# A change to a kernel

A Trainium2 kernel in Tile. Each change is traced through the code before it is run; then its result is given, and at the end why.

## The inputs

From the reference program:

~~~python
D_MODEL = 1024
BATCH = 1
SEQ = 1024
DEPTH = 1
CHUNK = 64
HEAD_DIM = 64
RW_WIDTH = 512
FX_WIDTH = 512
RW_HEADS = RW_WIDTH // HEAD_DIM
FX_HEADS = FX_WIDTH // HEAD_DIM
MIX_WIDTH = RW_WIDTH + FX_WIDTH
RW_DECAY_LORA = 32
RW_AAA_LORA = 32
RW_GATE_LORA = 96
RW_COLS = 3 * RW_WIDTH + RW_DECAY_LORA + RW_AAA_LORA + RW_GATE_LORA
FX_COLS = 4 * FX_WIDTH + FX_HEADS
IN_COLS = RW_COLS + FX_COLS
RW_SPLITS = [RW_WIDTH, 2 * RW_WIDTH, 3 * RW_WIDTH, 3 * RW_WIDTH + RW_DECAY_LORA,
             3 * RW_WIDTH + RW_DECAY_LORA + RW_AAA_LORA]
FX_SPLITS = [FX_WIDTH, 2 * FX_WIDTH, 3 * FX_WIDTH, 4 * FX_WIDTH]
RW_GN_EPS = 64e-5
QK_EPS = 1e-6
LN_EPS = 1e-5
Q_BLOCK = 128
N_EXPERTS = 32
TOP_K = 4
EXPERT_FF = D_MODEL
SWIGLU_ALPHA = 1.702
SWIGLU_LIMIT = 7.0
MOE_BLOCK = 128
DEEPNORM_ALPHA = (2 * DEPTH) ** 0.25
DEEPNORM_BETA = (8 * DEPTH) ** -0.25
kernel_name = 'hybrid_rwkv7_fox_moe_encoder'
~~~

The reference program's inputs, by name, type and shape:

~~~text
x: float32 [1, 1024, 1024]
ln_in_w: float32 [1024]
ln_in_b: float32 [1024]
w_in: float32 [1, 1024, 3752]
rw_mu: float32 [1, 1696]
rw_w0: float32 [1, 512]
rw_w2: float32 [1, 32, 512]
rw_a0: float32 [1, 512]
rw_a2: float32 [1, 32, 512]
rw_g2: float32 [1, 96, 512]
rw_k_k: float32 [1, 512]
rw_k_a: float32 [1, 512]
rw_r_k: float32 [1, 8, 64]
rw_gn_w: float32 [1, 512]
rw_gn_b: float32 [1, 512]
fx_b_f: float32 [1, 8]
fx_q_norm: float32 [1, 64]
fx_k_norm: float32 [1, 64]
w_o: float32 [1, 1024, 1024]
ln1_w: float32 [1, 1024]
ln1_b: float32 [1, 1024]
router_w: float32 [1, 1024, 32]
router_b: float32 [1, 32]
exp_w1: float32 [1, 32, 1024, 2048]
exp_b1: float32 [1, 32, 2048]
exp_w2: float32 [1, 32, 1024, 1024]
exp_b2: float32 [1, 32, 1024]
ln2_w: float32 [1, 1024]
ln2_b: float32 [1, 1024]
~~~

## The kernel

This version passes the check below. Parts that the changes do not touch are left out, as marked.

~~~python
import math
from contextlib import ExitStack
import concourse.bass as bass
import concourse.tile as tile
from concourse import mybir
from concourse._compat import with_exitstack
FT = mybir.dt.float32
FR = mybir.dt.float32r
BF = mybir.dt.bfloat16
I32 = mybir.dt.int32
U32 = mybir.dt.uint32
AF = mybir.ActivationFunctionType
OP = mybir.AluOpType
AX = mybir.AxisListType
PS = bass.MemoryType.PSUM
P = 128
S = 1024
D = 1024
KD = D // P
NT = S // P
# ... lines 21 to 23 left out
HD = 64
CW = math.exp(-0.5)
ALPHA = 2.0 ** 0.25
LN_EPS = 1e-5
# ... lines 28 to 31 left out
PKW = PK1 + 512
NE = 32
# ... lines 34 to 56 stand in the diff
        return bass.AP(tensor=ap.tensor, offset=ap.offset, ap=[[0, p], [1, n]])
    def f32(t):
        return t.bitcast(FT)
    const = ctx.enter_context(tc.tile_pool(name="const", bufs=1))
    dram = ctx.enter_context(tc.tile_pool(name="dram", bufs=1, space=bass.MemoryType.DRAM))
# ... lines 62 to 72 left out
    y_d = dram.tile([S, D], FT, name="y_d")
    c_d = dram.tile([8, S], FT, name="c_d")
    h1_d = dram.tile([S + CAP, D], FT, name="h1_d")
    u_d = dram.tile([S, D], FT, name="u_d")
    ya_d = dram.tile([S + CAP, D], FT, name="ya_d")
    tab_d = dram.tile([P, 2], FT, name="tab_d")
    tabi_d = dram.tile([P, 1], I32, name="tabi_d")
    pos_d = dram.tile([NE, P, NT], FT, name="pos_d")
    val_d = dram.tile([NE, P, NT, 8], BF, name="val_d")
    ji = const.tile([P, P], I32, name="ji")
    gp.iota(ji, pattern=[[1, P]], base=0, channel_multiplier=-1)
    ident = const.tile([P, P], FT, name="ident")
    ve.tensor_scalar(ident, ji, 0.0, None, op0=OP.is_equal)
# ... lines 86 to 100 left out
    stg = tc.tile_pool(name="stg", bufs=2)
    st = stg.__enter__()
    def load_w(src, ncols=256):
        raw = st.tile([P, KD, 256], FT, name="raw")
# ... lines 105 to 112 left out
    with tc.tile_pool(name="lnp", bufs=2, side="right") as lp:
        lw = lp.tile([P, D], FT, name="lw", bufs=1)
        lb = lp.tile([P, D], FT, name="lb", bufs=1)
# ... lines 116 to 125 left out
                ps = pa.tile([P, 4, P], FT, name="tr", bufs=2)
# ... lines 127 to 146 left out
    rw_prep(tc, A, dict(locals()))
    fx_project(tc, A, dict(locals()))
    rp_.__exit__(None, None, None)
# ... lines 150 to 155 stand in the diff
    pf = psF.__enter__()
    rw_ = tc.tile_pool(name="rw", bufs=1, reuse_waits="tile")
    rw = rw_.__enter__()
    fx_ = tc.tile_pool(name="fx", bufs=1, side="right", reuse_waits="tile")
    fx = fx_.__enter__()
    yf = [fx.tile([P, NT, P], FT, name=f"yf{i}") for i in range(4)]
    rw_scan(tc, A, dict(locals()))
    pair = fox(tc, A, dict(locals()))
    for pr in range(3):
        for _ in pair(pr):
# ... lines 166 to 168 left out
    mo = ctx.enter_context(tc.tile_pool(name="mo", bufs=1, reuse_waits="tile"))
    vals = mo.tile([P, NE, NT, 8], BF, name="vals")
    posf = mo.tile([P, NE, NT], FT, name="posf")
# ... lines 172 to 195 stand in the diff
    ve = nc.vector
    a = pool.tile([P, n], FT, name="rq_a")
    r = pool.tile([P, n], FT, name="rq_r")
    t = pool.tile([P, n], FT, name="rq_t")
    ve.tensor_scalar(a, v, scale, eps, op0=OP.mult, op1=OP.add)
    ve.tensor_scalar(t.bitcast(I32), a.bitcast(I32), 1, None, op0=OP.logical_shift_right)
    ve.tensor_scalar(r.bitcast(I32), t.bitcast(I32), -1.0, 1597463007.0, op0=OP.mult, op1=OP.add)
    for _ in range(3):
# ... lines 204 to 206 left out
        ve.tensor_tensor(r, r, t, op=OP.mult)
    return r
def layer_norm2(nc, pool, x, w, b, name):
    ve = nc.vector
# ... lines 211 to 213 left out
    mv = pool.tile([P, 2], FT, name="ln_mv")
# ... lines 215 to 220 left out
    ve.tensor_tensor(h, h, w, op=OP.mult)
    nc.gpsimd.tensor_tensor(h, h, b, op=OP.add)
    return h
def layer_norm(nc, pool, x, w, b, name="h"):
    ve = nc.vector
    stt = pool.tile([P, 2, 6], FT, name="ln_st")
    ve.bn_stats(stt[:, 0], x[:, 0:512])
    ve.bn_stats(stt[:, 1], x[:, 512:1024])
    mv = pool.tile([P, 2], FT, name="ln_mv")
    ve.bn_aggr(mv, stt)
    rs = rsqrt(nc, pool, mv[:, 1:2], 1, 1.0, LN_EPS)
    h = pool.tile([P, D], FT, name=name)
    ve.tensor_scalar(h, x, mv[:, 0:1], rs, op0=OP.subtract, op1=OP.mult)
    ve.tensor_tensor(h, h, w, op=OP.mult)
    ve.tensor_tensor(h, h, b, op=OP.add)
    return h
def rw_project(tc, A, L):
    nc = tc.nc
    ve, ac, pe, gp, sp = nc.vector, nc.scalar, nc.tensor, nc.gpsimd, nc.sync
# ... lines 240 to 242 left out
    with ExitStack() as cx:
        ew = cx.enter_context(tc.tile_pool(name="ew", bufs=1, side="right"))
# ... lines 245 to 272 left out
        ac.activation(sgd, sgd, AF.Tanh, scale=0.5)
        ve.tensor_scalar(sgd, sgd, 0.5, 0.5, op0=OP.mult, op1=OP.add)
# ... lines 275 to 280 left out
        ac.activation(e, e, AF.Tanh, scale=0.5)
        ve.tensor_scalar(e, e, 0.5, 0.5, op0=OP.mult, op1=OP.add)
        ac.activation(e, e, AF.Ln)
        ve.scalar_tensor_tensor(e, z, 0.0, e, op0=OP.min, op1=OP.add)
        ve.memset(z, 1.0)
        ve.tensor_tensor_scan(z, z, e, 0.0, op0=OP.mult, op1=OP.add)
# ... lines 287 to 336 left out
            bh = ew.tile([P, S], FT, name="bh")
# ... lines 338 to 351 left out
        sp.dma_start(mub, bass.AP(tensor=A["mu_v"].tensor, offset=A["mu_v"].offset, ap=[[0, P], [1, 512]]))
# ... lines 353 to 371 left out
    ve, ac, gp, sp = nc.vector, nc.scalar, nc.gpsimd, nc.sync
    pa, load_w, ts_mm, fx_d, ssq, fp = (L[k] for k in ("pa", "load_w", "ts_mm", "fx_d", "ssq", "rp"))
# ... lines 374 to 384 left out
def rw_prep(tc, A, L):
    nc = tc.nc
    ve, ac, pe, gp, sp = nc.vector, nc.scalar, nc.tensor, nc.gpsimd, nc.sync
    pa, rw, ident, ji = (L[k] for k in ("pa", "rp", "ident", "ji"))
# ... lines 389 to 405 left out
    gp.affine_select(bm, bm, pattern=[[-16, 8], [0, 16]], compare_op=OP.is_ge, fill=0.0, base=0, channel_multiplier=1)
    gp.affine_select(bm, bm, pattern=[[16, 8], [0, 16]], compare_op=OP.is_ge, fill=0.0, base=15, channel_multiplier=-1)
# ... lines 408 to 429 left out
            ps = pa.tile(SH, FT, name="tr", bufs=2)
# ... lines 431 to 440 left out
    tr = rw.tile([P, 4, 16, 2, 16], FT, name="tri")
    gp.memset(tr, 0.0)
    tm = rw.tile([P, 4, 225], FT, name="trt")
    T, R = tr[:, :, :, 0], tr[:, :, :, 1]
    one = rw.tile([P, 64], FT, name="one")
# ... lines 446 to 459 left out
    for c in range(NCH):
# ... lines 461 to 478 left out
        T, R = t0[:, 0], t0[:, 1]
# ... lines 480 to 483 left out
        ve.tensor_tensor(t1, mm(R, W), T, op=OP.add)
        ve.tensor_tensor(r1, mm(W, R), R, op=OP.add)
        W = tl("wm")
        ac.copy(W, mm(M32, t1))
        ve.tensor_tensor(r2, mm(W, r1), r1, op=OP.add)
# ... lines 489 to 491 left out
    ve, ac, pe, gp, sp = nc.vector, nc.scalar, nc.tensor, nc.gpsimd, nc.sync
    pb, rw, wc, bon, bcast = (L[k] for k in ("pb", "rw", "wc", "bon", "bcast"))
    pk_d, vp_d, y_d, ar_d = (L[k] for k in ("pk_d", "vp_d", "y_d", "ar_d"))
# ... lines 495 to 502 left out
    vbd, xbd, st = zring("vbd", 3), zring("xbd", 2), zring("st", 2)
# ... lines 504 to 521 left out
        akt, bt, kt, arb, R = v(0), v(512), v(1024), v(1536, 64), v(PK1)
        s_old, s_new = st[c % 2], st[(c + 1) % 2]
        X = xbd[c % 2]
# ... lines 525 to 560 left out
        m = rw.tile([P, 8], FT, name="gm", bufs=2)
        ve.tensor_reduce(m, y3, axis=AX.X, op=OP.add)
        ve.tensor_scalar(m, m, 1.0 / HD, None, op0=OP.mult)
        ve.tensor_tensor(y3, y3, b3(m), op=OP.subtract)
# ... lines 565 to 567 left out
        ve.tensor_reduce(v, sq, axis=AX.X, op=OP.add)
        r = rsqrt(nc, rw, v, 8, 1.0 / HD, GN_EPS)
        ve.tensor_tensor(y3, y3, b3(r), op=OP.mult)
        ve.tensor_tensor(y, y, gnw, op=OP.mult)
# ... lines 572 to 575 left out
        gp.tensor_tensor(vt, vt, gnb, op=OP.add)
        ve.tensor_tensor(y, y, vt, op=OP.add)
        ps = pb.tile([P, 512], FT, name="us", bufs=2)
        pe.matmul(ps, sgd[:, n], g2, start=True, stop=True)
        ve.tensor_tensor(y, y, ps, op=OP.mult)
# ... lines 581 to 586 left out
def fox(tc, A, L):
    nc = tc.nc
    ve, ac, pe, gp, sp = nc.vector, nc.scalar, nc.tensor, nc.gpsimd, nc.sync
    f32, pa, const, ident, ji, fx, yf = (L[k] for k in ("f32", "pf", "const", "ident", "ji", "fx", "yf"))
# ... lines 591 to 597 left out
    ve.tensor_scalar(mkb, ji, 0.0, BIG, op0=OP.is_gt, op1=OP.mult)
# ... lines 599 to 603 left out
        sp.dma_start(cb, bass.AP(tensor=r.tensor, offset=r.offset, ap=[[0, P], [1, S]]))
        raw = fx.tile([P, NT, 4, HD], FT, name="qkvo", bufs=HB)
# ... lines 606 to 615 left out
            ps = pa.tile([P, 2, 2, P], FT, name="tr", bufs=2)
# ... lines 617 to 630 left out
        cb, raw, qh, ql, kt = head
# ... lines 632 to 650 left out
    def pair(pr):
        heads = [prepare(2 * pr + a) for a in range(2)]
        yo = yf[pr]
        for t in range(NT):
# ... lines 655 to 662 left out
                    ps = pa.tile([P, 4, P], FT, name="tr", bufs=2)
# ... lines 664 to 677 left out
            o2 = pa.tile([P, 2, HD], FT, name="tr", bufs=2)
# ... lines 679 to 681 left out
            yield t
    return pair
def post_mix(tc, A, L):
# ... lines 685 to 691 stand in the diff
        h = p3.tile([P, D], FR, name="woh", bufs=4)
        ac.copy(h, raw)
        l = p3.tile([P, D], FR, name="wol", bufs=4)
        ve.tensor_tensor(l, raw, f32(h), op=OP.subtract)
        return h, l
    def turn(src):
        ps = ps3.tile([P, 4, P], FT, name="tr")
# ... lines 699 to 703 left out
        ve.tensor_tensor(ml, ps, f32(mh), op=OP.subtract)
        return mh, ml
    def product(mh, ml, w, c):
        m = slice(512 * c, 512 * c + 512)
        ps = ps3.tile([P, 512], FT, name="mm")
        for k in range(4):
            pe.matmul(ps, mh[:, k], w[k][0][:, m], start=(k == 0), stop=False)
            pe.matmul(ps, mh[:, k], w[k][1][:, m], start=False, stop=False)
# ... lines 712 to 732 stand in the diff
    for t in range(NT):
        gp.memset(vals[:, :, t, 1], float(t))
    zr = p3.tile([P, D], FT, name="h", bufs=2)
# ... lines 736 to 739 left out
    def half():
        for t in range(NT):
# ... lines 742 to 748 left out
                q, ps = product(*m, wa, c)
                ve.scalar_tensor_tensor(h[:, q], h[:, q], ALPHA, ps, op0=OP.mult, op1=OP.add)
# ... lines 751 to 759 stand in the diff
    def rows(t):
        n = slice(t * P, (t + 1) * P)
        u = p3.tile([P, D], FT, name="u", tag="h", bufs=2)
# ... lines 763 to 767 left out
        h1 = layer_norm2(nc, p3, u, L["lw"], L["lb"], name="h1")
        sp.dma_start(h1_d[n, :], h1)
# ... lines 770 to 776 stand in the diff
            for j in range(4):
                pe.transpose(ps[:, j], h1[:, (4 * g + j) * P:(4 * g + j + 1) * P], ident)
            ac.copy(ht[:, 4 * g:4 * g + 4], ps)
        lp = ps3.tile([P, 4, NE], FT, name="sm")
# ... lines 781 to 790 left out
        nm = p3.tile([P, 1], FT, name="nm", bufs=2)
        ve.tensor_scalar(nm, mx[:, 0:1], -1.0, None, op0=OP.mult)
# ... lines 793 to 799 stand in the diff
            ve.tensor_reduce(mk, oh.rearrange("p k e -> p e k"), axis=AX.X, op=OP.add)
        pp = ps3.tile([P, NE], FT, name="sm")
        pe.matmul(pp, one, run, start=True, stop=False)
        pe.matmul(pp, tri, mk, start=False, stop=True)
        ve.reciprocal(sm, sm)
        ve.tensor_scalar(ev, ev, sm, None, op0=OP.mult)
        ve.tensor_tensor(oh, oh, ev[:, :, None].to_broadcast([P, 4, NE]), op=OP.mult)
        G = p3.tile([P, NE], FT, name="G", bufs=2)
# ... lines 808 to 811 left out
        ve.tensor_tensor(run, run, mk, op=OP.add)
        ve.tensor_scalar(vals[:, :, t, 6], posf[:, :, t], 255.0, None, op0=OP.min)
        g1 = p3.tile([P, NE], FT, name="g1", bufs=2)
        ve.tensor_copy(vals[:, :, t, 3], G)
# ... lines 816 to 825 stand in the diff
            ps = ps3.tile([P, 512], FT, name="sm")
# ... lines 827 to 881 stand in the diff
        ve.tensor_tensor(le, le, cap, op=OP.mult)
        ve.tensor_reduce(bx[:, 1:2], le, axis=AX.X, op=OP.add)
# ... lines 884 to 922 stand in the diff
            return pv, n
        def mark(pv, n, pos):
# ... lines 925 to 962 stand in the diff
            def piece(g):
                ps = pq.tile([P, 4, P], FT, name="tr")
# ... lines 965 to 970 left out
        def front(xg, xe):
            todo, (xh, xl) = turn(xg, "x")
            if xe is None:
                return todo, (xh, xl, None)
            xt = ep.tile([P, KD, CX], FT, name="xt", bufs=2)
            def piece():
                ps = pq.tile([P, KD, CX], FT, name="tr")
                for j in range(KD):
# ... lines 979 to 1005 stand in the diff
            for c, m in enumerate(cols):
                pe.matmul(ps[:, c], sel, bh[:, m], start=True, stop=False)
            def extra(k, raw):
                if px is None:
                    return
                if k == 0:
                    for c, m in enumerate(cols):
                        pe.matmul(px[32 * c:32 * c + 32], f32(sel[:, 0:CX]), f32(bh[:, m]), start=True, stop=False)
                for c, m in enumerate(cols):
# ... lines 1015 to 1028 stand in the diff
            ve.tensor_scalar(g, glu, LIMIT, None, op0=OP.min)
            ac.activation(sg, g, AF.Sigmoid, scale=SWI)
# ... lines 1031 to 1033 left out
        def act(ps, px):
            g, l, sg = (ep.tile([P, 4, 256], FT, name=n + "m") for n in "gls")
            turns, (ah, al) = turn(l.rearrange("p c f -> p (c f)"), "a")
            def half(i):
# ... lines 1038 to 1042 left out
            ax = ep.tile([P, 2, P], FT, name="ax", bufs=2)
            def extra():
                swiglu(px[:, 0:256], px[:, 256:512], gx, lx, sx)
            def piece():
                pt = pq.tile([P, 2, P], FT, name="tr")
                for j in range(2):
# ... lines 1049 to 1056 stand in the diff
                for c in range(2 if px is not None else 0):
                    for kk in range(2):
                        m = slice(1024 * kk + 512 * c, 1024 * kk + 512 * c + 512)
                        g = 2 * c + kk
# ... lines 1061 to 1067 stand in the diff
                        for c in range(2):
                            m = slice(1024 * kk + 512 * c, 1024 * kk + 512 * c + 512)
                            pe.matmul(po[:, c], x[:, k], w[:, m], start=(k == 0 and x is ah and w is h), stop=z)
# ... lines 1071 to 1077 stand in the diff
            gp.indirect_dma_start(out=ya_d, out_offset=bass.IndirectOffsetOnAxis(ap=idx[:, 0:1], axis=0), in_=o, in_offset=None, compute_op=OP.add)
            if px is None:
                return
            ox = ep.tile([CX, 2, 512], FT, name="ox")
            for c in range(2):
                q0, q1 = slice(64 * c, 64 * c + 32), slice(64 * c + 32, 64 * c + 64)
                tmp = ep.tile([CX, 512], FT, name="otm")
                ac.activation(tmp, px[q1], AF.Copy, scale=gate[q1, 1:2])
                ve.scalar_tensor_tensor(ox[:, c], px[q0], gate[0:32, 1:2], tmp, op0=OP.mult, op1=OP.add)
            gp.indirect_dma_start(out=ya_d, out_offset=bass.IndirectOffsetOnAxis(ap=idx[0:CX, 1:2], axis=0),
                                  in_=ox.rearrange("p c n -> p (c n)"), in_offset=None, compute_op=OP.add)
        w1 = lambda e: (lambda k: A["w1"][bass.ds(e, 1), k].rearrange("e p f -> (e p) f"))
        w2 = lambda e: (lambda b: A["w2"][bass.ds(e, 1), b].rearrange("e p f -> (e p) f"))
# ... lines 1091 to 1162 stand in the diff
            sp.dma_start(ei, L["tabi_d"][bass.ds(i, 1), :])
            row = L["tab_d"][bass.ds(i, 1), :]
# ... lines 1165 to 1167 left out
            pos = ep.tile([P, NT], FT, name="pos")
            sp.dma_start(pos, L["pos_d"][bass.ds(e, 1)].rearrange("e p t -> p (e t)"))
            val = ep.tile([P, NT, 8], BF, name="val")
            sp.dma_start(val, L["val_d"][bass.ds(e, 1)].rearrange("e p t c -> p (e t) c"))
# ... lines 1172 to 1182 stand in the diff
            run_all(parts + turns)
            down(KD, *a, gate, idx)
def final_norm(tc, A, L):
# ... lines 1186 to 1201 stand in the diff
    import numpy as np
# ... lines 1203 to 1242 left out
    with tile.TileContext(nc, schedule_with_timeline_sim=True) as tc:
# ... lines 1244 to 1246 left out
~~~

## The check

Each version is built for the chip and then run in the instruction-level simulator with its race detector on. The run must end, and the outputs must be finite and agree with the reference within bounds. A version can fail by a data race, a semaphore race, a deadlock, NaN or inf, wrong values, a read of memory that it has not written, or a refusal by the build. The simulator fills memory that was never written with NaN and refuses most reads of bytes that still belong to an earlier tile. Tile gives a tile its slot at its first write; tiles of one tag take their slots in the order in which the code first writes them, while other ready work may be reordered; a deadlock over slots is found when the kernel is built. The race detector takes semaphore waits and drains, with what follows from them, as order. Queue order serves between TensorE's matmuls and transposes, except in the row-tile case below; on another engine it does not order a compute instruction's write after an earlier compute instruction's read, whatever the distance. It also counts as data races, when nothing orders them, two engines on one PSUM bank and 32-partition quadrant, reads included; two matmuls from different row tiles of one tiling mode into one bank and quadrant; and two Pool instructions in which different Q7 cores both read or both write the same 16 partitions, the cores being counted from each operand's start partition. A wait on an engine's compute instruction covers its earlier compute instructions. Most reads of SBUF or PSUM bytes last written under another tensor's name are refused, padding included.

## Change 1, to the kernel above

~~~diff
--- before.py
+++ after.py
@@ -34,23 +34,29 @@
 FF = 1024
 CX = 32
 CAP = P + CX
-NH = 20
-XF = 5
-UT = (0, 1, 2)
-UB = 1
-DP = 0
-DT = 3
+NH = 18
+SEQ = (0, *range(NE - 1, NH, -1), *range(NH - 1, 0, -1), NH)
+FIRST = 10
+XP = (5, 6, 7)
+TP = (9, 12, 15)
+SLP = 1
+MP = 8
+DP = 8
+AH = (2, 3)
+EH = 3
+FG = (0, 3, 6, 8)
+FV = (7,)
 HB = 3
 SB = 4
 PB = 3
 RB = 6
 WB = 4
-POOL_H = (3, 7)
-POOL_L = (3, 7, 10)
+POOL_H = (5, 8, 11)
+POOL_L = (10, 11)
 SWI = 1.702
 LIMIT = 7.0
 @with_exitstack
-def hybrid_kernel(ctx: ExitStack, tc: tile.TileContext, A, out):
+def hybrid_kernel(ctx: ExitStack, tc: tile.TileContext, A, out, dbg=None, upto=99):
     nc = tc.nc
     ve, ac, pe, gp, sp = nc.vector, nc.scalar, nc.tensor, nc.gpsimd, nc.sync
     def bcast(ap, n, p=P):
@@ -150,6 +156,8 @@
     psA.__exit__(None, None, None)
     stg.__exit__(None, None, None)
     p1.__exit__(None, None, None)
+    if upto < 2:
+        return
     psR = tc.tile_pool(name="psR", bufs=1, space=PS, reuse_waits="tile")
     pb = psR.__enter__()
     psF = tc.tile_pool(name="psF", bufs=1, space=PS, side="right", reuse_waits="tile")
@@ -172,24 +180,55 @@
     tot = mo.tile([P, 1], I32, name="tot")
     order = mo.tile([1, NE], I32, name="order")
     pick = mo.tile([64, NE], FT, name="pick")
+    ioc = mo.tile([P, CAP], BF, name="ioc")
     p3_ = tc.tile_pool(name="p3", bufs=1, reuse_waits="tile")
     p3 = p3_.__enter__()
     ps3_ = tc.tile_pool(name="ps3", bufs=1, space=PS, reuse_waits="tile")
     ps3 = ps3_.__enter__()
-    half, rows, route, finish = post_mix(tc, A, dict(locals()))
+    half, rows, route, rank, table, slots, lead_oh, lead_pick, pr = post_mix(tc, A, dict(locals()))
     half()
     last = None
     for t in pair(3):
         h1 = rows(t)
         if last is not None:
-            route(*last)
+            route(*last)()
         last = (t, h1)
-    route(*last)
+    if dbg is not None and "y" in dbg:
+        for i in range(4):
+            sp.dma_start(y_d[:, 512 + i * P:512 + (i + 1) * P].rearrange("(t p) d -> p t d", p=P), yf[i])
+        sp.dma_start(dbg["y"], y_d)
     fx_.__exit__(None, None, None)
     psF.__exit__(None, None, None)
-    finish()
+    wr = ctx.enter_context(tc.tile_pool(name="wr", bufs=1, side="right", reuse_waits="tile"))
+    raws, highs = [], []
+    for k in range(RB):
+        raws.append(wr.tile([P, 2 * FF], FT, name="raw", bufs=RB))
+        sp.dma_start(raws[k], A["w1"][FIRST, k])
+    ons = wr.tile([64, P], FT, name="ons")
+    ve.memset(ons, 1.0)
+    def select(pick):
+        sel = wr.tile([64, P], FR, name="sel", bufs=2)
+        ve.tensor_scalar(sel, ons, pick, None, op0=OP.mult)
+        return sel
+    first_sel = select(lead_pick)
+    bh = wr.tile([64, 2 * FF], FR, name="bh")
+    for i in range(2):
+        q = slice(i * FF, (i + 1) * FF)
+        b1 = wr.tile([NE, FF], FT, name="b1", tag=("xg", "xe")[i])
+        sp.dma_start(b1, A["b1"][:, q])
+        ac.copy(bh[0:32, q], b1)
+        ve.tensor_tensor(bh[32:64, q], b1, f32(bh[0:32, q]), op=OP.subtract)
+    rest = route(*last)
+    first = slots(vals[:, FIRST], lead_oh, CAP, ps3, "sm", wr)
+    for k in range(EH):
+        highs.append(wr.tile([P, 2 * FF], FR, name="wh", bufs=WB))
+        ac.copy(highs[k], raws[k])
+    rank()
+    rest()
     ps3_.__exit__(None, None, None)
     p3_.__exit__(None, None, None)
+    if upto < 3:
+        return
     experts(tc, A, dict(locals()))
     final_norm(tc, A, dict(locals()))
 def rsqrt(nc, pool, v, n, scale, eps):
@@ -685,7 +724,7 @@
     nc = tc.nc
     ve, ac, pe, gp, sp = nc.vector, nc.scalar, nc.tensor, nc.gpsimd, nc.sync
     f32, ident, ji, bcast, h_d, y_d, h1_d, ya_d, u_d = (L[k] for k in ("f32", "ident", "ji", "bcast", "h_d", "y_d", "h1_d", "ya_d", "u_d"))
-    vals, posf, p3, ps3, yf = (L[k] for k in ("vals", "posf", "p3", "ps3", "yf"))
+    vals, posf, ioc, mo, p3, ps3, yf = (L[k] for k in ("vals", "posf", "ioc", "mo", "p3", "ps3", "yf"))
     def load_wo(k):
         raw = p3.tile([P, D], FT, name="wor", bufs=2)
         sp.dma_start(raw, A["w_o"][:, k, :])
@@ -712,21 +751,21 @@
             pe.matmul(ps, ml[:, k], w[k][0][:, m], start=False, stop=(k == 3))
         return m, ps
     wa = [load_wo(k) for k in range(4)]
-    io_i = p3.tile([P, NE], I32, name="io_i")
+    io_i = mo.tile([P, NE], I32, name="io_i")
     gp.iota(io_i, pattern=[[1, NE]], base=0, channel_multiplier=0)
-    io = p3.tile([P, NE], FT, name="io")
+    io = mo.tile([P, NE], FT, name="io")
     ve.tensor_copy(io, io_i)
-    pid_i = p3.tile([P, 1], I32, name="pid_i")
+    pid_i = mo.tile([P, 1], I32, name="pid_i")
     gp.iota(pid_i, pattern=[[0, 1]], base=0, channel_multiplier=1)
-    pid = p3.tile([P, 1], FT, name="pid")
+    pid = mo.tile([P, 1], FT, name="pid")
     ve.tensor_copy(pid, pid_i)
-    pidb = p3.tile([P, 1], BF, name="pidb")
+    pidb = mo.tile([P, 1], BF, name="pidb")
     ve.tensor_copy(pidb, pid_i)
-    tri = p3.tile([P, P], BF, name="tri")
+    tri = mo.tile([P, P], BF, name="tri")
     ve.tensor_scalar(tri, ji, 0.0, None, op0=OP.is_gt)
-    one = p3.tile([P, P], BF, name="one")
+    one = mo.tile([P, P], BF, name="one")
     ve.memset(one, 1.0)
-    run = p3.tile([P, NE], BF, name="run")
+    run = mo.tile([P, NE], BF, name="run")
     ve.memset(run, 0.0)
     gp.memset(vals, 1.0)
     gp.tensor_copy(vals[:, :, :, 0], pid_i[:, :, None].to_broadcast([P, NE, NT]))
@@ -751,9 +790,15 @@
             sp.dma_start(u_d[n, :], h)
         L["wb"] = [load_wo(4 + k) for k in range(4)]
         for nm, src, sh in (("lw", bcast(A["ln1_w"], D), [P, D]), ("lb", bcast(A["ln1_b"], D), [P, D]),
-                            ("rb", bcast(A["router_b"], NE), [P, NE]), ("b2", A["b2"], [NE, D])):
+                            ("rb", bcast(A["router_b"], NE), [P, NE])):
             L[nm] = p3.tile(sh, FT, name="p3" + nm)
             sp.dma_start(L[nm], src)
+        raw = p3.tile([96, D], FT, name="b2r", tag="wor", bufs=2)
+        for i in range(3):
+            sp.dma_start(raw[32 * i:32 * i + 32], A["b2"])
+        L["b2"] = p3.tile([96, D], FR, name="b2s")
+        ac.copy(L["b2"], raw)
+        ve.tensor_tensor(L["b2"][64:96], raw[64:96], f32(L["b2"])[64:96], op=OP.subtract)
         L["rwt"] = p3.tile([P, KD + 3, NE], FT, name="rwt")
         gp.memset(L["rwt"][:, KD:], 0.0)
         sp.dma_start(L["rwt"][:, :KD], A["router_w"])
@@ -770,7 +815,7 @@
         return h1
     def route(t, h1):
         n = slice(t * P, (t + 1) * P)
-        rw, rb, b2 = L["rwt"], L["rb"], L["b2"]
+        rw, rb = L["rwt"], L["rb"]
         ht = p3.tile([P, KD, P], FT, name="ht", tag="wor", bufs=2)
         for g in range(2):
             ps = ps3.tile([P, 4, P], FT, name="tr")
@@ -793,7 +838,7 @@
         ev = p3.tile([P, 4], FT, name="ev", bufs=2)
         sm = p3.tile([P, 1], FT, name="sm", bufs=2)
         ac.activation(ev, mx[:, 0:4], AF.Exp, bias=nm, accum_out=sm)
-        oh = p3.tile([P, 4, NE], FT, name="oh", bufs=2)
+        oh = p3.tile([P, 4, NE], FT, name="oh")
         ve.tensor_tensor(oh, io[:, None, :].to_broadcast([P, 4, NE]), xf[:, :, None].to_broadcast([P, 4, NE]), op=OP.is_equal)
         mk = p3.tile([P, NE], BF, name="mk", bufs=2)
         with nc.allow_low_precision("zeros and ones"):
@@ -816,10 +861,17 @@
         ve.tensor_tensor(g1, G, vals[:, :, t, 3], op=OP.subtract)
         ve.tensor_copy(vals[:, :, t, 4], g1)
         ve.tensor_tensor(vals[:, :, t, 5], g1, vals[:, :, t, 4], op=OP.subtract)
-        gt_ = ps3.tile([P, P], FT, name="sm")[:NE]
-        pe.transpose(gt_, G, ident)
-        gt = p3.tile([NE, P], FT, name="gt", bufs=2)
-        ac.copy(gt, gt_)
+        ve.tensor_tensor(lead_oh[:, t], ioc, vals[:, FIRST, t, 6:7].to_broadcast([P, CAP]), op=OP.is_equal)
+        return lambda: rest(t, h1, G)
+    def rest(t, h1, G):
+        n = slice(t * P, (t + 1) * P)
+        b2 = L["b2"]
+        ps = ps3.tile([96, P], FT, name="sm")
+        for i in range(3):
+            pe.transpose(ps[32 * i:32 * i + 32], G, ident)
+        gt = p3.tile([96, P], FR, name="gt")
+        ac.copy(gt, ps)
+        ve.tensor_tensor(gt[32:64], ps[32:64], f32(gt)[32:64], op=OP.subtract)
         yi = p3.tile([P, D], FT, name="yi", tag="wor", bufs=2)
         for c in range(2):
             q = slice(512 * c, 512 * c + 512)
@@ -827,55 +879,102 @@
             pe.matmul(ps, gt, b2[:, q], start=True, stop=True)
             ve.scalar_tensor_tensor(yi[:, q], h1[:, q], ALPHA, ps, op0=OP.mult, op1=OP.add)
         sp.dma_start(ya_d[n, :], yi)
-    def finish():
-        sp.dma_start(L["val_d"].rearrange("e p t c -> p e (t c)"), vals.rearrange("p e t c -> p e (t c)"))
+    ioc_i = p3.tile([P, CAP], I32, name="ioc_i", tag="wor", bufs=2)
+    gp.iota(ioc_i, pattern=[[1, CAP]], base=0, channel_multiplier=0)
+    ve.tensor_copy(ioc, ioc_i)
+    lead_oh = mo.tile([P, NT, CAP], BF, name="lead_oh")
+    ts_i = mo.tile([P, 2], I32, name="ts_i")
+    gp.iota(ts_i[:, 0:1], pattern=[[0, 1]], base=S, channel_multiplier=1)
+    for g in range(4):
+        gp.iota(ts_i[32 * g:32 * g + 32, 1:2], pattern=[[0, 1]], base=S + P, channel_multiplier=1)
+    tsl = mo.tile([P, 2], FT, name="tsl")
+    ve.tensor_copy(tsl, ts_i)
+    def slots(pv, oh, n, pq, tag, wr):
+        nh = 2 if n == CAP else 1
+        ps = pq.tile([P, 2, 6], FT, name="slots", tag=tag)
+        for t in range(NT):
+            pe.matmul(ps[:, 0], oh[:, t, 0:P], pv[:, t, 0:6], start=(t == 0), stop=(t == NT - 1))
+        for g in range(4 if nh == 2 else 0):
+            for t in range(NT):
+                pe.matmul(ps[32 * g:32 * g + 32, 1], oh[:, t, P:CAP], pv[:, t, 0:6], start=(t == 0), stop=(t == NT - 1))
+        sv = mo.tile([P, 2, 6], FT, name="sv")[:, :nh]
+        ve.tensor_copy(sv, ps[:, :nh])
+        a = mo.tile([P, 2], FT, name="sa")[:, :nh]
+        ve.scalar_tensor_tensor(a, sv[:, :, 1], 128.0, sv[:, :, 0], op0=OP.mult, op1=OP.add)
+        tb = tsl[:, :nh]
+        b = mo.tile([P, 2], FT, name="sb")[:, :nh]
+        ve.tensor_tensor(b, sv[:, :, 2], tb, op=OP.mult)
+        ve.tensor_tensor(a, a, tb, op=OP.add)
+        idx = mo.tile([P, 2], I32, name="idx", bufs=4)[:, :nh]
+        ve.tensor_tensor(idx, a, b, op=OP.subtract)
+        gate = mo.tile([P, 2], FT, name="gate", bufs=4)[:, :nh]
+        ve.tensor_reduce(gate, sv[:, :, 3:6], axis=AX.X, op=OP.add)
+        xg, xe = wr.tile([P, D], FT, name="xg"), None
+        gp.indirect_dma_start(out=xg, out_offset=None, in_=h1_d, in_offset=bass.IndirectOffsetOnAxis(ap=idx[:, 0:1], axis=0))
+        if nh == 2:
+            xe = wr.tile([CX, D], FT, name="xe")
+            gp.indirect_dma_start(out=xe, out_offset=None, in_=h1_d, in_offset=bass.IndirectOffsetOnAxis(ap=idx[0:CX, 1:2], axis=0))
+        return gate, idx, (xg, xe)
+    pr_i = mo.tile([64, 1], I32, name="pr_i")
+    for h in range(2):
+        gp.iota(pr_i[32 * h:32 * h + 32], pattern=[[0, 1]], base=0, channel_multiplier=1)
+    pr = mo.tile([64, 1], FT, name="pr")
+    ve.tensor_copy(pr, pr_i)
+    lead_pick = mo.tile([64, 1], FT, name="lead_pick")
+    ve.tensor_scalar(lead_pick, pr, float(FIRST), None, op0=OP.is_equal)
+    lead = mo.tile([P, NE], FT, name="lead")
+    ve.tensor_scalar(lead, io, float(FIRST), 4096.0, op0=OP.is_equal, op1=OP.mult)
+    lead1 = mo.tile([P, 1], FT, name="lead1")
+    ve.tensor_scalar(lead1, pid, float(FIRST), 4096.0, op0=OP.is_equal, op1=OP.mult)
+    cnt = mo.tile([P, NE], FT, name="cnt")
+    cap = mo.tile([P, NE], FT, name="cap")
+    def rank():
         ps = ps3.tile([P, NE], FT, name="tr")
         pe.matmul(ps, one, run, start=True, stop=True)
-        cnt = p3.tile([P, NE], FT, name="cnt")
+        cl = mo.tile([P, NE], FT, name="cl")
+        ve.tensor_tensor(cl, ps, lead, op=OP.add)
         ve.tensor_copy(cnt, ps)
         ps = ps3.tile([P, NE], FT, name="tr")
         pe.matmul(ps[:NE, 0:1], run, one[:, 0:1], start=True, stop=True)
-        cc = p3.tile([NE, 1], FT, name="cc")
-        ve.tensor_copy(cc, ps[:NE, 0:1])
         q = slice(0, NE)
-        bt = p3.tile([NE, NE], BF, name="bt")
-        eq = p3.tile([NE, NE], BF, name="eq")
-        ve.tensor_scalar(eq, cnt[q], cc, None, op0=OP.is_equal)
+        cc = mo.tile([NE, 1], FT, name="cc")
+        ve.tensor_tensor(cc, ps[:NE, 0:1], lead1[q], op=OP.add)
+        bt = mo.tile([NE, 64], BF, name="bt")
+        eq = mo.tile([NE, NE], BF, name="eq")
+        ve.tensor_scalar(eq, cl[q], cc, None, op0=OP.is_equal)
         ve.tensor_tensor(eq, eq, tri[q, q], op=OP.mult)
-        ve.scalar_tensor_tensor(bt, cnt[q], cc, eq, op0=OP.is_lt, op1=OP.add)
-        rk = ps3.tile([P, NE], FT, name="tr")
-        pe.matmul(rk, one[q], bt, start=True, stop=True)
-        cap = p3.tile([P, NE], FT, name="cap")
-        ve.tensor_scalar(cap, rk, NH - 0.5, float(CX), op0=OP.is_lt, op1=OP.mult)
-        ve.tensor_scalar(cap, cap, float(P), None, op0=OP.add)
+        for h in range(2):
+            ve.scalar_tensor_tensor(bt[:, NE * h:NE * h + NE], cl[q], cc, eq, op0=OP.is_lt, op1=OP.add)
         rc = ps3.tile([P, NE], FT, name="tr")
-        bt2 = p3.tile([NE, 64], BF, name="bt2")
-        for h in range(2):
-            ve.tensor_copy(bt2[:, NE * h:NE * h + NE], bt)
-        pe.matmul(rc[:64, 0:1], bt2, one[q, 0:1], start=True, stop=True)
-        rcs = p3.tile([64, 1], FT, name="rcs")
+        pe.matmul(rc[:64, 0:1], bt, one[q, 0:1], start=True, stop=True)
+        rcs = mo.tile([64, 1], FT, name="rcs")
         ve.tensor_copy(rcs, rc[:64, 0:1])
         ve.tensor_scalar(L["pick"], io[0:64], rcs, None, op0=OP.is_equal)
-        pkb = p3.tile([NE, NE], BF, name="pkb")
+        pkb = mo.tile([NE, NE], BF, name="pkb")
         ve.tensor_copy(pkb, L["pick"][q])
         ps = ps3.tile([P, NE], FT, name="tr")
         pe.matmul(ps[0:1], pidb[q], pkb, start=True, stop=True)
         ve.tensor_copy(L["order"], ps[0:1])
-        nb = p3.tile([P, NE], FT, name="nb")
+        rk = ps3.tile([P, NE], FT, name="tr")
+        pe.matmul(rk, one[q], bt[:, q], start=True, stop=True)
+        ve.tensor_scalar(cap, rk, NH - 0.5, float(CX), op0=OP.is_lt, op1=OP.mult)
+        ve.tensor_scalar(cap, cap, float(P), None, op0=OP.add)
+    def table():
+        nb = mo.tile([P, NE], FT, name="nb")
         ve.memset(nb, 0.0)
         ve.tensor_tensor(cnt, cnt, cap, op=OP.subtract)
         for j in range(S // P - 1):
             ve.scalar_tensor_tensor(nb, cnt, float(P * j), nb, op0=OP.is_gt, op1=OP.add)
-        ci = p3.tile([P, NE], FT, name="ci")
+        ci = mo.tile([P, NE], FT, name="ci")
         ve.memset(ci, 1.0)
         ve.tensor_tensor_scan(ci, ci, nb, 0.0, op0=OP.mult, op1=OP.add)
         ve.tensor_copy(L["tot"], ci[:, NE - 1:NE])
-        tab = p3.tile([P, 2], FT, name="tab")
-        le = p3.tile([P, NE], FT, name="le")
+        tab = mo.tile([P, 2], FT, name="tab")
+        le = mo.tile([P, NE], FT, name="le")
         ve.tensor_scalar(le, ci, pid, None, op0=OP.is_le)
         ve.tensor_reduce(tab[:, 0:1], le, axis=AX.X, op=OP.add)
         ve.tensor_scalar(tab[:, 0:1], tab[:, 0:1], NE - 1.0, None, op0=OP.min)
-        bx = p3.tile([P, 2], FT, name="bx")
+        bx = mo.tile([P, 2], FT, name="bx")
         ve.tensor_tensor(le, le, nb, op=OP.mult)
         ve.tensor_reduce(bx[:, 0:1], le, axis=AX.X, op=OP.add)
         ve.tensor_scalar(le, io, tab[:, 0:1], None, op0=OP.is_equal)
@@ -884,39 +983,23 @@
         ve.tensor_tensor(bx[:, 0:1], pid, bx[:, 0:1], op=OP.subtract)
         ve.scalar_tensor_tensor(tab[:, 1:2], bx[:, 0:1], float(P), bx[:, 1:2], op0=OP.mult, op1=OP.add)
         sp.dma_start(L["tab_d"], tab)
-        tabi = p3.tile([P, 1], I32, name="tabi")
+        tabi = mo.tile([P, 1], I32, name="tabi")
         ve.tensor_copy(tabi, tab[:, 0:1])
         sp.dma_start(L["tabi_d"], tabi)
-        sp.dma_start(L["pos_d"].rearrange("e p t -> p e t"), posf)
-    return half, rows, route, finish
+    return half, rows, route, rank, table, slots, lead_oh, lead_pick, pr
 def experts(tc, A, L):
     nc = tc.nc
     ve, ac, pe, gp, sp = nc.vector, nc.scalar, nc.tensor, nc.gpsimd, nc.sync
     f32, ident, h1_d, ya_d, mo = (L[k] for k in ("f32", "ident", "h1_d", "ya_d", "mo"))
     with ExitStack() as cx:
-        wp = cx.enter_context(tc.tile_pool(name="wp", bufs=1))
-        ep = cx.enter_context(tc.tile_pool(name="ep", bufs=1))
-        pq = cx.enter_context(tc.tile_pool(name="pq", bufs=1, space=PS))
-        bh = ep.tile([64, 2 * FF], FR, name="bh")
-        for i in range(4):
-            b1 = ep.tile([NE, FF // 2], FT, name="b1r", tag="gm")
-            q = slice(i * FF // 2, (i + 1) * FF // 2)
-            sp.dma_start(b1, A["b1"][:, q])
-            ac.copy(bh[0:32, q], b1)
-            ve.tensor_tensor(bh[32:64, q], b1, f32(bh[0:32, q]), op=OP.subtract)
-        ons = ep.tile([64, P], FT, name="ons")
-        ve.memset(ons, 1.0)
-        ioc_i = ep.tile([P, CAP], I32, name="ioc_i")
-        gp.iota(ioc_i, pattern=[[1, CAP]], base=0, channel_multiplier=0)
-        ioc = ep.tile([P, CAP], BF, name="ioc")
-        ve.tensor_copy(ioc, ioc_i)
-        ts_i = ep.tile([P, 2], I32, name="ts_i")
-        gp.iota(ts_i[:, 0:1], pattern=[[0, 1]], base=S, channel_multiplier=1)
-        for g in range(4):
-            gp.iota(ts_i[32 * g:32 * g + 32, 1:2], pattern=[[0, 1]], base=S + P, channel_multiplier=1)
-        tsl = ep.tile([P, 2], FT, name="tsl")
-        ve.tensor_copy(tsl, ts_i)
-        def slots(e, xtra):
+        wr = L["wr"]
+        ep = cx.enter_context(tc.tile_pool(name="ep", bufs=1, reuse_waits="tile"))
+        wp = cx.enter_context(tc.tile_pool(name="wp", bufs=1, side="right", reuse_waits="tile"))
+        pq = cx.enter_context(tc.tile_pool(name="pq", bufs=1, space=PS, reuse_waits="tile"))
+        bh, ioc, select, pr = (L[k] for k in ("bh", "ioc", "select", "pr"))
+        o = ep.tile([P, D], FT, name="o")
+        ox = ep.tile([CX, 2, 512], FT, name="ox")
+        def record(e, xtra):
             n = CAP if xtra else P
             pv = ep.tile([P, NT, 8], BF, name="pv", bufs=2)
             sp.dma_start(pv, L["val_d"][bass.ds(e, 1)].rearrange("e p t c -> p (e t) c"))
@@ -925,38 +1008,6 @@
             oh = ep.tile([P, NT, CAP], BF, name="oh")[:, :, :n]
             ve.tensor_tensor(oh, ioc[:, None, :n].to_broadcast([P, NT, n]), pos.to_broadcast([P, NT, n]), op=OP.is_equal)
             return oh
-        def fetch(pv, oh, n):
-            xtra = n == CAP
-            ps = pq.tile([P, 2, 6], FT, name="tr")
-            for t in range(NT):
-                pe.matmul(ps[:, 0], oh[:, t, 0:P], pv[:, t, 0:6], start=(t == 0), stop=(t == NT - 1))
-            for g in range(4 if xtra else 0):
-                for t in range(NT):
-                    pe.matmul(ps[32 * g:32 * g + 32, 1], oh[:, t, P:CAP], pv[:, t, 0:6], start=(t == 0), stop=(t == NT - 1))
-            gate, idx = finish(ps, 2 if xtra else 1)
-            return gate, idx, gather(idx, xtra)
-        def finish(ps, nh):
-            sv = ep.tile([P, 2, 6], FT, name="sv")[:, :nh]
-            ve.tensor_copy(sv, ps[:, :nh])
-            gate = ep.tile([P, 2], FT, name="gate", bufs=4)[:, :nh]
-            ve.tensor_reduce(gate, sv[:, :, 3:6], axis=AX.X, op=OP.add)
-            a = ep.tile([P, 2], FT, name="sa")[:, :nh]
-            ve.scalar_tensor_tensor(a, sv[:, :, 1], 128.0, sv[:, :, 0], op0=OP.mult, op1=OP.add)
-            tb = tsl[:, :nh]
-            ve.tensor_tensor(a, a, tb, op=OP.add)
-            b = ep.tile([P, 2], FT, name="sb")[:, :nh]
-            ve.tensor_tensor(b, sv[:, :, 2], tb, op=OP.mult)
-            idx = ep.tile([P, 2], I32, name="idx", bufs=4)[:, :nh]
-            ve.tensor_tensor(idx, a, b, op=OP.subtract)
-            return gate, idx
-        def gather(idx, xtra):
-            xg = ep.tile([P, D], FT, name="xg")
-            gp.indirect_dma_start(out=xg, out_offset=None, in_=h1_d, in_offset=bass.IndirectOffsetOnAxis(ap=idx[:, 0:1], axis=0))
-            if not xtra:
-                return xg, None
-            xe = ep.tile([CX, D], FT, name="xe")
-            gp.indirect_dma_start(out=xe, out_offset=None, in_=h1_d, in_offset=bass.IndirectOffsetOnAxis(ap=idx[0:CX, 1:2], axis=0))
-            return xg, xe
         def turn(src, name):
             th = ep.tile([P, KD, P], FR, name=name + "h", bufs=2)
             tl = ep.tile([P, KD, P], FR, name=name + "l", bufs=2)
@@ -979,27 +1030,24 @@
                     pe.transpose(ps[:, j], xe[:, j * P:(j + 1) * P], ident[0:CX, 0:CX])
                 ac.copy(xt, ps)
             return todo + [piece], (xh, xl, xt)
-        stream, raws, ready, pool = [], [], [], set()
+        stream, raws, highs, ready, pool = [], L["raws"], L["highs"], [], set()
         def weights(j, ahead):
             while len(raws) < min(j + RB, len(stream)):
-                raw = wp.tile([P, 2 * FF], FT, name="raw", bufs=RB)
+                raw = wr.tile([P, 2 * FF], FT, name="raw", bufs=RB)
                 sp.dma_start(raw, stream[len(raws)]())
                 raws.append(raw)
             while len(ready) < min(j + 1 + ahead, len(stream)):
                 i = len(ready)
                 raw = raws[i]
-                h = wp.tile([P, 2 * FF], FR, name="wh", bufs=WB)
-                ac.copy(h, raw)
+                if i == len(highs):
+                    highs.append(wr.tile([P, 2 * FF], FR, name="wh", bufs=WB))
+                    ac.copy(highs[i], raw)
+                h = highs[i]
                 l = wp.tile([P, 2 * FF], FR, name="wl", bufs=WB)
                 (gp if i in pool else ve).tensor_tensor(l, raw, f32(h), op=OP.subtract)
                 ready.append((raw, h, l))
             return ready[j]
-        def select(pick):
-            sel = ep.tile([64, P], FR, name="sel", bufs=2)
-            ve.tensor_scalar(sel, ons, pick, None, op0=OP.mult)
-            return sel
-        def up(j0, sel, xh, xl, xt, fill=()):
-            fill = dict(fill)
+        def up(j0, sel, xh, xl, xt, step=lambda s: None):
             ps = pq.tile([P, 4, 512], FT, name="h")
             px = pq.tile([P, 512], FT, name="ex") if xt is not None else None
             cols = [slice(512 * c, 512 * c + 512) for c in range(4)]
@@ -1015,14 +1063,14 @@
                     pe.matmul(px[32 * c:32 * c + 32], xt[:, k], raw[:, m], start=False, stop=(k == KD - 1))
             late = None
             for k in range(KD):
-                raw, h, l = weights(j0 + k, WB - 1 - (xt is not None))
+                raw, h, l = weights(j0 + k, AH[xt is not None])
                 for x, w, z in ((xh, h, False), (xh, l, False), (xl, h, k == KD - 1)):
                     for c, m in enumerate(cols):
                         pe.matmul(ps[:, c], x[:, k], w[:, m], start=False, stop=z)
                 if late is not None:
                     extra(*late)
                 late = (k, raw)
-                run_all(fill.get(k, ()))
+                step(k)
             extra(*late)
             return ps, px
         def swiglu(glu, lin, g, l, sg):
@@ -1049,8 +1097,7 @@
                     pe.transpose(pt[:, j], lx[:, j * P:(j + 1) * P], ident)
                 ac.copy(ax, pt)
             return [extra, lambda: half(0), lambda: half(1)], turns + [piece], (ah, al, ax)
-        def down(j0, ah, al, ax, gate, idx, fill=()):
-            fill = dict(fill)
+        def down(j0, ah, al, ax, gate, idx, step=lambda s: None):
             po = pq.tile([P, 2, 512], FT, name="o")
             px = pq.tile([P, 512], FT, name="ex") if ax is not None else None
             def extra(b, raw):
@@ -1061,7 +1108,7 @@
                         pe.matmul(px[32 * g:32 * g + 32], ax[:, kk, 32 * b:32 * b + 32], raw[:, m], start=(b == 0), stop=(b == 3))
             late = None
             for b in range(4):
-                raw, h, l = weights(j0 + b, WB - 1 - (ax is not None))
+                raw, h, l = weights(j0 + b, AH[ax is not None])
                 for kk in range(2):
                     k = 2 * b + kk
                     for x, w, z in ((ah, h, False), (ah, l, False), (al, h, k == KD - 1)):
@@ -1071,7 +1118,7 @@
                 if late is not None:
                     extra(*late)
                 late = (b, raw)
-                run_all(fill.get(b, ()))
+                step(KD + b)
             extra(*late)
             o = ep.tile([P, D], FT, name="o")
             ac.activation(o, po.rearrange("p c n -> p (c n)"), AF.Copy, scale=gate[:, 0:1])
@@ -1091,72 +1138,85 @@
         order = L["order"]
         es = {}
         def expert(r):
+            if r == 0:
+                return FIRST
             if r not in es:
-                es[r] = sp.value_load(order[0:1, r:r + 1], min_val=0, max_val=NE - 1)
+                es[r] = sp.value_load(order[0:1, SEQ[r]:SEQ[r] + 1], min_val=0, max_val=NE - 1)
             return es[r]
         def run_all(todo):
             for f in todo:
                 f()
         info = {}
         def begin(r):
-            info[r] = slots(expert(r), r < NH)
+            info[r] = record(expert(r), SEQ[r] < NH)
         def begin2(r):
             pv, n = info[r]
-            info[r] = (pv, mark(pv, n, pv[:, :, 6:7]), n, select(L["pick"][:, r:r + 1]))
-        def begin3(r):
-            info[r] = (info[r][3],) + fetch(*info[r][:3])
-        def begin4(r, i):
-            sel, gate, idx, xs = info[r][:4]
-            if i == 0:
-                todo, x = front(*xs)
-                info[r] = (sel, gate, idx, xs, x, todo)
-            todo = info[r][5]
-            if i < len(todo):
-                todo[i]()
+            info[r] = (pv, mark(pv, n, pv[:, :, 6:7]), n, select(L["pick"][:, SEQ[r]:SEQ[r] + 1]))
+        def begin3(r, xs=None):
+            pv, oh, n, sel = info[r]
+            xs = xs or L["slots"](pv, oh, n, pq, "tr", wr)
+            todo, x = front(*xs[2])
+            info[r] = (sel, *xs[:2], x)
+            return todo
+        jobs = {}
+        def plan(r, where, f):
+            jobs.setdefault(12 * r + where, []).append(f)
+        def step(r, s):
+            for f in jobs.pop(12 * r + s, ()):
+                f()
         at = {}
         for r in range(NE + 1):
             if r < NE:
                 at["u", r] = len(stream)
-                pool |= {len(stream) + k for k in (POOL_H if r < NH else POOL_L) if k < KD}
+                pool |= {len(stream) + k for k in (POOL_H if SEQ[r] < NH else POOL_L) if k < KD}
                 stream += [lambda r=r, k=k: w1(expert(r))(k) for k in range(KD)]
             if r:
                 at["d", r - 1] = len(stream)
-                pool |= {len(stream) + k - KD for k in (POOL_H if r - 1 < NH else POOL_L) if k >= KD}
+                pool |= {len(stream) + k - KD for k in (POOL_H if SEQ[r - 1] < NH else POOL_L) if k >= KD}
                 stream += [lambda r=r, b=b: w2(expert(r - 1))(b) for b in range(4)]
         with tc.manual_schedule():
-            begin(0)
-            begin2(0)
-            begin3(0)
-            for i in range(3):
-                begin4(0, i)
-            prev, turns = None, []
+            info[0] = None, None, CAP, L["first_sel"]
+            pool.add(0)
+            todo = begin3(0, L["first"])
+            weights(0, 1)
+            run_all(todo[:1])
+            ac.dma_start(L["val_d"].rearrange("e p t c -> p e (t c)"), L["vals"].rearrange("p e t c -> p e (t c)"))
+            run_all(todo[1:])
+            ac.dma_start(L["pos_d"].rearrange("e p t -> p e t"), L["posf"])
+            begin(1)
+            plan(0, 0, lambda: begin2(1))
+            prev = None
             for r in range(NE):
-                sel, gate, idx, _, x, _ = info[r]
-                n = r + 1
-                fill = {k: [f] for k, f in zip(UT, turns)}
-                if n < NE:
-                    begin(n)
-                    fill.setdefault(UB, []).append(lambda: begin2(n))
-                    fill.setdefault(UB + 1, []).append(lambda: begin3(n))
-                    for i in range(3):
-                        fill.setdefault(XF + i, []).append(lambda i=i: begin4(n, i))
-                hid = up(at["u", r], sel, *x, fill=fill)
+                def third(r=r + 1):
+                    for i, f in enumerate(begin3(r)):
+                        plan(r - 1, XP[i], f)
+                def second(r=r + 2):
+                    begin2(r)
+                if r + 1 < NE:
+                    plan(r, max(SLP, 1 if r == 0 else SLP), third)
+                if r + 2 < NE:
+                    plan(r, MP, second)
+                sel, gate, idx, x = info[r]
+                hid = up(at["u", r], sel, *x, lambda s: step(r, s))
                 parts, turns, a = act(*hid)
                 run_all(parts[:-2])
+                for i in range(2):
+                    jobs.setdefault(12 * r + DP + i, []).insert(0, parts[i - 2])
+                for w, f in zip(TP, turns):
+                    plan(r, w, f)
+                if r + 2 < NE:
+                    begin(r + 2)
+                if r == 1:
+                    L["table"]()
                 if prev is not None:
-                    fill = {DP: parts[-2:-1], DP + 1: parts[-1:], DT: turns[:1]}
-                    turns = turns[1:]
-                    down(at["d", r - 1], *prev, fill=fill)
+                    down(at["d", r - 1], *prev, lambda s: step(r, s))
                 else:
-                    run_all(parts[-2:])
+                    for s in range(4):
+                        step(r, KD + s)
                 prev = (*a, gate, idx)
-            run_all(turns)
+            for s in range(KD):
+                step(NE, s)
             down(at["d", NE - 1], *prev)
-        pr_i = ep.tile([64, 1], I32, name="pr_i")
-        for h in range(2):
-            gp.iota(pr_i[32 * h:32 * h + 32], pattern=[[0, 1]], base=0, channel_multiplier=1)
-        pr = ep.tile([64, 1], FT, name="pr")
-        ve.tensor_copy(pr, pr_i)
         n = nc.values_load(L["tot"][0:1, 0:1], min_val=0, max_val=NE)
         with tc.For_i(0, n, 1) as i:
             ei = ep.tile([1, 1], I32, name="ei")
@@ -1172,11 +1232,12 @@
             ve.tensor_scalar(pos, pos, cur[:, 1:2], None, op0=OP.subtract)
             pick = ep.tile([64, 1], FT, name="pick")
             ve.tensor_tensor(pick, pr, cur[0:64, 0:1], op=OP.is_equal)
-            gate, idx, xs = fetch(val, mark(val, P, pos[:, :, None]), P)
+            gate, idx, xs = L["slots"](val, mark(val, P, pos[:, :, None]), P, pq, "tr", wr)
             todo, x = front(*xs)
             run_all(todo)
             stream[:] = [lambda k=k: w1(e)(k) for k in range(KD)] + [lambda b=b: w2(e)(b) for b in range(4)]
             raws.clear()
+            highs.clear()
             ready.clear()
             pool.clear()
             parts, turns, a = act(*up(0, select(pick), *x))
@@ -1186,16 +1247,62 @@
     nc = tc.nc
     ve, ac, gp, sp = nc.vector, nc.scalar, nc.gpsimd, nc.sync
     ya_d, bcast, out = L["ya_d"], L["bcast"], L["out"]
-    with tc.tile_pool(name="fn", bufs=3) as fp:
-        lw = fp.tile([P, D], FT, name="l2w", bufs=1)
-        sp.dma_start(lw, bcast(A["ln2_w"], D))
-        lb = fp.tile([P, D], FT, name="l2b", bufs=1)
-        sp.dma_start(lb, bcast(A["ln2_b"], D))
+    with tc.tile_pool(name="fn", bufs=1, reuse_waits="tile") as fp:
+        ys = [fp.tile([P, D], FT, name=f"fy{t}") for t in range(NT)]
+        w = fp.tile([P, D], FT, name="l2w")
+        b = fp.tile([P, D], FT, name="l2b")
         for t in range(NT):
-            n = slice(t * P, (t + 1) * P)
-            y = fp.tile([P, D], FT, name="fy")
-            sp.dma_start(y, ya_d[n, :])
-            sp.dma_start(out[n, :], layer_norm(nc, fp, y, lw, lb))
+            sp.dma_start(ys[t], ya_d[t * P:(t + 1) * P, :])
+            if t == 0:
+                ac.dma_start(w, bcast(A["ln2_w"], D))
+            elif t == 2:
+                ac.dma_start(b, bcast(A["ln2_b"], D))
+        mv = fp.tile([P, NT, 2], FT, name="fmv")
+        st = fp.tile([P, NT, 2, 6], FT, name="fst")
+        def chain(g0, g1):
+            a, r, h = (fp.tile([P, g1 - g0], FT, name=f"f{x}{g0}") for x in "arh")
+            ve.tensor_scalar(a, mv[:, g0:g1, 1], LN_EPS, None, op0=OP.add)
+            yield r
+            ve.tensor_scalar(h.bitcast(I32), a.bitcast(I32), 1, None, op0=OP.logical_shift_right)
+            yield
+            ve.tensor_scalar(r.bitcast(I32), h.bitcast(I32), -1.0, 1597463007.0, op0=OP.mult, op1=OP.add)
+            yield
+            for _ in range(3):
+                ve.tensor_tensor(h, r, r, op=OP.mult)
+                yield
+                ve.tensor_tensor(h, h, a, op=OP.mult)
+                yield
+                ve.tensor_scalar(h, h, -0.5, 1.5, op0=OP.mult, op1=OP.add)
+                yield
+                ve.tensor_tensor(r, r, h, op=OP.mult)
+                yield
+        def last(g0, g1, r):
+            for t in range(g0, g1):
+                (ve if t in FV else gp).scalar_tensor_tensor(ys[t], ys[t], r[:, t - g0:t - g0 + 1], b, op0=OP.mult, op1=OP.add)
+                sp.dma_start(out[t * P:(t + 1) * P, :], ys[t])
+        with tc.manual_schedule():
+            run = None
+            for g0, g1 in zip(FG, FG[1:]):
+                for t in range(g0, g1):
+                    for i in range(4):
+                        if i < 2:
+                            ve.bn_stats(st[:, t, i], ys[t][:, 512 * i:512 * i + 512])
+                        elif i == 2:
+                            ve.bn_aggr(mv[:, t], st[:, t])
+                        else:
+                            ve.scalar_tensor_tensor(ys[t], ys[t], mv[:, t, 0:1], w, op0=OP.subtract, op1=OP.mult)
+                        if run is not None and next(run[0], run) is run:
+                            last(*run[1:])
+                            run = None
+                if run is not None:
+                    for _ in run[0]:
+                        pass
+                    last(*run[1:])
+                c = chain(g0, g1)
+                run = (c, g0, g1, next(c))
+            for _ in run[0]:
+                pass
+            last(*run[1:])
 def L_lor(lor, which):
     return lor[32 * which:32 * which + 32]
 def host(inputs):
~~~

### Trace

1. Diff in order.
- Constants: NH 20 to 18; SEQ, FIRST=10, job positions, AH=(2,3), EH=3, FG, FV.
- Driver: pool `wr` (raw x6, wh x4, ons, sel x2, bh, xg, xe); early w1 loads, bias split and expert-10 slots before `rank()`.
- `post_mix`: small tiles move from p3 to mo; b2 becomes a 96-row FR split; `route` returns `rest`; `finish` splits into `rank` and `table`; `slots` joins fetch, finish and gather.
- `experts`: pools get `reuse_waits="tile"`; fills become `plan`/`step` jobs keyed 12*r+s.
- `final_norm`: eight resident tiles and a staged chain, part of it on Pool.

2. SEQ. 0, then 31..19 (13 entries), 17..1 (17), then 18: 32 distinct ranks. `rank()` gives cap 160 where rank < 17.5, ranks 0..17; the stream uses `SEQ[r] < NH`, the same set. Does expert 10 really hold rank 0? `lead` adds 4096 along the free axis and `lead1` adds it along partitions; counts are at most 1024, so no expert exceeds it. `expert(0)` returns 10 and `lead_pick` is one on partitions 10 and 42, matching the high and low rows of `bh`.

3. b2. Three loads fill raw[0:96]. `ac.copy` rounds all 96 rows; rows 64:96 become the residue. In `rest`, three transposes fill ps[0:96] in three column tiles (distinct quadrants); rows 32:64 of gt become the residue. The sum is high*high + low*high + high*low. ACT and VectorE both read this bank: the subtraction reads gt, which the copy writes, so it follows the copy. Each VectorE operand pair starts in one quadrant (2 and 2; 1 and 1). gt and b2 are written in every row before the K=96 matmul.

4. PSUM for `slots`. Driver call: tag "sm" in ps3. The [:,0] group ends before the column-1 groups start in the same bank. The Trainium skill's PSUM page says that `first_mm` clears bits and not data, over the bank and the quadrants written, so column 0 survives. Column-1 groups are in separate quadrants. In experts the tag is "tr", and h 4 + ex 1 + o 2 + tr 1 makes 8 banks.

5. First writers. ioc is written through ioc_i before `route` uses it; lead_oh[:, t] is written in all eight routes, the last before `slots`. tsl, pr, io, tri, one and run are in mo, so they outlive p3; in SBUF `table`, called at r=1, touches only mo tiles, cnt and cap, which `rank` has written. ts_i is covered: column 0 whole, column 1 by four quadrants. xg takes the slot that b1 held on 32 partitions, but the gather rewrites 128 rows; xe rewrites all its 32 rows. The zero rows of h1_d and ya_d come from lines 736 to 739, not shown; the diff leaves them alone.

6. DRAM. Last `rows` writes h1_d, then `slots` gathers from it; both are tile accesses that Tile orders. val_d and pos_d are now written by ACT DMAs inside the manual section, before `begin(1)` reads val_d on SP; Tile still adds the waits. `rest()` writes ya_d before `experts` issues its accumulating scatters.

7. Weight rings. At start raws has 6 entries and highs 3. `weights(0, 1)` finds i=0 and 1 below len(highs), takes the existing copies and makes only wl. In `up(0)`, AH[True]=3 gives ready 0..3; i=3 equals len(highs) and makes the fourth wh. At j=1, i=4 needs slot 0, whose matmuls (k=0) are issued already. Is AH=3 with xt too far, because `extra` runs a step late? `extra` reads raw and xt, not h or l, so wh and wl are free. Raw j+5 does take the slot of raw j-1, whose late `extra` comes after matmuls j. SP waits there for PE; PE at step j needs h and l for j, whose raw arrived long before, so PE proceeds and frees it. No cycle.

8. Jobs, r=0. (0,0) begin2(1); (0,1) third: slots and gather for expert 1, then pieces at 5 and 6. parts[-2], parts[-1] go first at 8 and 9, `second` for r=2 at 8, turn 0 at 9. `prev` is None, so steps 8..11 run explicitly. (1,0) and (1,3) carry the other turns, inside `up(1)`.

9. Middle trip r=15. `begin(17)` precedes step 8, where begin2(17) marks oh; oh(16) was consumed at (15,1), so bufs=1 suffices. pv: 17 takes the slot of 15, consumed at (14,1). sel(17) at step 8 takes the slot of sel(15), whose bias matmuls opened `up(15)`. gate and idx live for 14, 15, 16: three of four. xg(16) is gathered at (15,1), turned at 5 and 6, free before (16,1). lm(14) is last read at (15,0), before half(0) at (15,8); lx(14) at (15,3), before `extra` at the end of `up(15)`. ah: 15 is written at (15,9) while `down(14)` reads the other slot.

10. Last trip. r=31 plans no successors; steps 8..11 run in `down(30)`; `step(NE, 0..7)` runs key 384; then `down(31)`. No key stays unrun. The unused outer `o` and `ox` are never written, so they take no slot.

11. Overflow loop. `highs.clear()` sits beside `raws.clear()` and `ready.clear()`, so i equals len(highs) at each step and fresh copies are made. xt is None there, ahead 2.

12. `final_norm`. ys[t] and w, b loaded before use by tracked writes. Chain g0=0 first yields r, then 14 more ops; exhaustion returns the sentinel and `last` runs. Result is ((y-mean)*w)*r + b, the same formula. Groups 0..2, 3..5, 6..7 all reach `last`. The Pool op takes three SBUF operands, none in PSUM, all from partition 0. The Trainium skill does not say whether Pool takes scalar_tensor_tensor, so a build refusal is not excluded.

13. Space. wr is 6*8 + 4*8 + 8 + 8 + 1.5 KiB; these came from wp and ep. New in the expert phase is mainly lead_oh at 2.5 KiB plus small mo tiles. The total with const cannot be formed from the printed lines.

14. Weighing. No certain fault is found. The riskiest new access is the early use of raws, highs and expert-10 slots across pools, closed by `if i == len(highs)` and by the rank bonus. Residual risks are the Pool operation, space, and deadlock in the rewritten manual order. The forecast is a pass.

Verdict before the run: it passes the check (chance of passing: 73 in 100).

### Result

The version was refused by the build.

~~~text
ValueError: I-22879: Engine Pool is invalid for TensorScalarPtr instruction. Must be DVE. A scalar_tensor_tensor runs only on the Vector engine (DVE), and the compiler refuses the program. Use nc.vector.scalar_tensor_tensor
  line 1351, in kernel: hybrid_kernel(tc, aps, out)
  line 233, in hybrid_kernel: final_norm(tc, A, dict(locals()))
  line 1300, in final_norm: last(*run[1:])
  line 1281, in last: (ve if t in FV else gp).scalar_tensor_tensor(ys[t], ys[t], r[:, t - g0:t - g0 + 1], b, op0=OP.mult, op1=OP.add)
~~~

## Why change 1 failed

Another version passed the same check. Against the failing version (the hunks that bear on the fault; 7 others are left out):

~~~diff
--- before.py
+++ after.py
@@ -44,8 +44,8 @@
 DP = 8
 AH = (2, 3)
 EH = 3
-FG = (0, 3, 6, 8)
-FV = (7,)
+FG = (0, 2, 4, 6, 8)
+FV = (4, 6, 7)
 HB = 3
 SB = 4
 PB = 3
@@ -1278,7 +1271,12 @@
                 yield
         def last(g0, g1, r):
             for t in range(g0, g1):
-                (ve if t in FV else gp).scalar_tensor_tensor(ys[t], ys[t], r[:, t - g0:t - g0 + 1], b, op0=OP.mult, op1=OP.add)
+                rt = r[:, t - g0:t - g0 + 1]
+                if t in FV:
+                    ve.scalar_tensor_tensor(ys[t], ys[t], rt, b, op0=OP.mult, op1=OP.add)
+                else:
+                    ac.activation(ys[t], ys[t], AF.Copy, scale=rt)
+                    gp.tensor_tensor(ys[t], ys[t], b, op=OP.add)
                 sp.dma_start(out[t * P:(t + 1) * P, :], ys[t])
         with tc.manual_schedule():
             run = None
~~~

`last` holds `(ve if t in FV else gp).scalar_tensor_tensor(ys[t], ys[t], r[:, t - g0:t - g0 + 1], b, op0=OP.mult, op1=OP.add)`. With `FV = (7,)`, tiles 0 to 6 take `gp`. The first call of `last` has g0 = 0, so t = 0 already asks the Pool engine for this instruction. The builder refuses it there: "Engine Pool is invalid for TensorScalarPtr instruction. Must be DVE."

The deciding rule comes from the message: a `scalar_tensor_tensor` runs only on the Vector engine.

The replacement body of `last` cures the fault. Tiles in `FV` keep `ve.scalar_tensor_tensor`. The others split the operation: `ac.activation(ys[t], ys[t], AF.Copy, scale=rt)` does the per-partition multiply, and `gp.tensor_tensor(ys[t], ys[t], b, op=OP.add)` does the add, a form that passing code already gives to Pool. The formula is unchanged. The new `FV = (4, 6, 7)` and `FG` only share the tiles out differently; alone they would leave Pool with the forbidden instruction.

On a chip. The build refuses this version, so no program exists and nothing reaches a chip.

The trace in hindsight. Step 12 reached the line but its test, true as far as it goes, was the wrong one: "The Pool op takes three SBUF operands, none in PSUM". It tested memory and start partition, not whether the engine has the instruction. It then left the refusal "not excluded", and step 14 let it count as a residual risk. The printed code gave the warning: every other printed `scalar_tensor_tensor` is on `ve`, while the printed compute on `gp` is `iota`, `memset`, `affine_select`, `tensor_copy` and `tensor_tensor`. An instruction form new to an engine decided the case.

Step 12 also says that exhaustion returns the sentinel and `last` runs. The chain yields 15 times; one goes to `next(c)`, leaving 14. The second group makes 3 × 4 = 12 calls and the third 2 × 4 = 8, so the sentinel is never reached. The drain `for _ in run[0]` finishes each chain. The results are the same. Step 14's "No certain fault is found" falls with step 12.

To carry over. When a change moves an operation to another engine, especially by an expression such as `(ve if ... else gp).op`, check that the engine has that instruction. If it is the only such use on that engine in the code, treat refusal by the build as a main risk.
